# A change to a kernel

A Trainium2 kernel in raw Bass. Each change is traced through the code before it is run; then its result is given, and at the end why.

## The inputs

From the reference program:

~~~python
D_MODEL = 1024
BATCH = 1
SEQ = 1024
DEPTH = 1
D_MIX = D_MODEL
D_SGU = D_MIX // 2
SGU_GROUPS = 4
SGU_GROUP_DIM = D_SGU // SGU_GROUPS
CHUNK = 128
N_HEADS = 8
HEAD_DIM = (D_MIX - D_SGU) // N_HEADS
N_KV_HEADS = 2
GQA_GROUP = N_HEADS // N_KV_HEADS
ROT_DIM = HEAD_DIM // 4
ROPE_THETA = 500000.0
IDX_HEADS = 8
IDX_DIM = 64
TOPK_MAX = 256
Q_BLOCK = 128
D_FF = 4 * D_MODEL
EPS = 1e-6
COL_SIZES = (D_SGU, D_SGU,
             N_HEADS * HEAD_DIM,
             N_KV_HEADS * HEAD_DIM,
             N_KV_HEADS * HEAD_DIM,
             IDX_HEADS * IDX_DIM,
             IDX_DIM,
             IDX_HEADS)
D_IN = sum(COL_SIZES)
_first_inputs = first_inputs
_narrow_inputs = first_inputs
RWKV_WIDTH = D_MODEL // 2
RWKV_HEAD = 64
RWKV_HEADS = RWKV_WIDTH // RWKV_HEAD
DECAY_LORA = 64
AAA_LORA = 64
GATE_LORA = 128
LNX_EPS = 64e-5
DECAY_SCALE = math.exp(-0.5)
SSM_WIDTH = D_MODEL // 2
SSM_GROUP = 16
SSM_GROUPS = SSM_WIDTH // SSM_GROUP
SSM_STATE = 64
def setup_inputs(seed=0):
    out = dict(first_inputs(seed))
    for name, value in second_inputs(seed + 1).items():
        if name != "x":
            out[name + "_2"] = value
    return out
def setup_inputs(seed=0):
    import zlib
    import numpy as np
    out = dict(_drawn_inputs(seed))
    spreads = {}
    factors = {}
    for name, (base, spread) in spreads.items():
        noise = np.random.default_rng([zlib.crc32(name.encode()), seed]).standard_normal(out[name].shape)
        drawn = base * np.exp(spread * noise) if base else spread * noise
        out[name] = __import__('jax').numpy.asarray(drawn.astype(out[name].dtype))
    for name, factor in factors.items():
        out[name] = (out[name] * factor).astype(out[name].dtype)
    return out
~~~

## The kernel

This version passes the check below. Parts that the changes do not touch are left out, as marked.

~~~python
from contextlib import ExitStack
import numpy as np
import concourse.bass as bass
from concourse import mybir
P = 128
S = 1024
D = 1024
HALF = 512
KT = D // P
NT = S // P
D_SGU = 512
HEADS = 8
# ... lines 13 to 61 left out
        self.sem = nc.alloc_semaphore(name) if ctx is None else ctx.enter_context(nc.semaphore(name))
# ... lines 63 to 66 left out
    def __init__(self, of, base, every=1):
        self.sem, self.of, self.base, self.every = of.sem, of, base, every
    def at(self, count):
        return self.of.n + self.base + self.every * count
class Core:
# ... lines 72 to 99 left out
        self.dve_done = self.flag("dve_done")
# ... lines 101 to 116 left out
    def shared_flag(self, name):
        if name not in self.shared:
            self.shared[name] = Signal(self.nc, self.ctx, name)
        return self.shared[name]
# ... lines 121 to 151 left out
    sem, value = chain
# ... lines 153 to 159 left out
    dve.tensor_tensor(out=low[:, k, :], in0=x[:, k, :], in1=high[:, k, :].bitcast(F32), op=ALU.subtract) \
        .then_inc(K.tile_split.sem, 1)
def prefetch(sp, K, after, used0, total):
    if after is None:
        return
    weights, cols = after
    for last in range(total - RING, total):
        slot = last % RING
        sp.wait_ge(K.slab_used.sem, used0 + RING + last + 1)
        sp.dma_start(K.ring[:, slot, 0:cols], weights[slot]).then_inc(K.slab_loaded[slot].sem, 16)
def rms_norm(nc, K, ctx, src, tiles, out, gain, bias=None, add=None, size=None, eps="eps",
             side=None, store=None):
    size = size or tiles * P
    with ExitStack() as ctx:
        sq = K.sbuf(ctx, "squares", [P, 2, S])
        odd = K.sbuf(ctx, "odd_squares", [P, S])
        root = K.sbuf(ctx, "root", [P, S])
        pairs = tiles // 2
# ... lines 178 to 184 stand in the diff
                    if side:
                        sp.dma_start(side[0], side[1]).then_inc(K.load_done.sem, 16)
                        K.load_done.n += 16
                        sp.wait_ge(K.load_done.sem, K.load_done.n)
                    if store is not None:
                        for t in range(tiles):
                            sp.wait_ge(K.scaled.sem, scaled0 + t + 1)
                            sp.dma_start(store[:, t, :], out[:, t, :]).then_inc(K.store_done.sem, 16)
                        K.store_done.n += 16 * tiles
                        sp.wait_ge(K.store_done.sem, K.store_done.n)
            @block.scalar
            def _(act):
                for p in range(pairs):
                    if p >= 2:
                        act.wait_ge(K.sq_used.sem, used0 + p - 1)
                    act.activation(sq[:, p % 2, :], src[:, 2 * p, :], ACT.Square).then_inc(K.sq_ready.sem, 1)
                act.wait_ge(K.sq_used.sem, used0 + pairs)
                act.activation(root[:], K.psum[:, 4:6, :], ACT.Ln, scale=1.0 / size, bias=K.col(eps)) \
# ... lines 203 to 232 left out
                    to = src if add is not None else out
                    dve.scalar_tensor_tensor(out=to[:, t, :], in0=src[:, t, :], scalar=gain(t), in1=root[:],
                                             op0=ALU.mult, op1=ALU.mult).then_inc(K.scaled.sem, 1)
                    if add is not None and t % 2 == 0:
                        dve.wait_ge(K.scaled.sem, scaled0 + t + 1)
                        dve.tensor_tensor(out=out[:, t, :], in0=src[:, t, :], in1=add[:, t, :], op=ALU.add)
            if add is not None:
                @block.gpsimd
                def _(pool):
                    for t in range(1, tiles, 2):
                        pool.wait_ge(K.scaled.sem, scaled0 + t + 1)
                        pool.tensor_tensor(out=out[:, t, :], in0=src[:, t, :], in1=add[:, t, :], op=ALU.add)
    K.sq_ready.n += pairs
    K.odd_ready.n += pairs
    K.pair_summed.n += pairs
    K.sq_used.n += pairs
    K.root_ready.n += 1
    K.scale_ready.n += 1
# ... lines 251 to 257 stand in the diff
                sp.dma_start(to, of).then_inc(K.load_done.sem, 16)
                K.load_done.n += 16
            sp.wait_ge(K.load_done.sem, K.load_done.n)
TWO_PI_1 = 6.28125
TWO_PI_2 = float(np.float32(np.frombuffer(np.array(
    [np.frombuffer(np.float32(2 * np.pi - 6.28125).tobytes(), np.uint32)[0] & 0xFFFFF000],
    np.uint32).tobytes(), np.float32)[0]))
TWO_PI_3 = float(2 * np.pi - 6.28125 - TWO_PI_2)
MAGIC = 12582912.0
PI_IN = 3.1415925
def reduce_angle(dve, c, out, turns, angle, shift):
    c(dve.tensor_scalar(turns, angle, float(1 / (2 * np.pi)), shift, op0=ALU.mult, op1=ALU.add))
    c(dve.tensor_scalar(turns, turns, MAGIC, None, op0=ALU.add))
    c(dve.tensor_scalar(turns, turns, -MAGIC, None, op0=ALU.add))
    c(dve.scalar_tensor_tensor(out=out, in0=turns, scalar=-TWO_PI_1, in1=angle, op0=ALU.mult, op1=ALU.add))
    c(dve.scalar_tensor_tensor(out=out, in0=turns, scalar=-TWO_PI_2, in1=out, op0=ALU.mult, op1=ALU.add))
    c(dve.scalar_tensor_tensor(out=out, in0=turns, scalar=-TWO_PI_3, in1=out, op0=ALU.mult, op1=ALU.add))
    if shift:
        c(dve.tensor_scalar(out, out, float(shift * 2 * np.pi), None, op0=ALU.add))
    c(dve.tensor_scalar(out, out, PI_IN, -PI_IN, op0=ALU.min, op1=ALU.max))
def opening(nc, K, x, of, cos, sin, room, w_val):
# ... lines 279 to 281 left out
    with ExitStack() as ctx:
# ... lines 283 to 287 left out
        other_sign, step_of_row = (K.sbuf(ctx, name, [P, 1]) for name in ("sign_of_partner", "signed_step_of_row"))
        rows_again = turns[0:16, 0:P]
        rows_ready, step_ready = (K.flag(n).sem for n in ("rows_again_ready", "step_of_row_ready"))
        landed = [K.shared_flag(f"landed_{n}") for n in range(4)]
        landed0 = [f.n for f in landed]
        row_kept, w_val_landed = K.shared_flag("mod_row_kept"), K.shared_flag("w_val_landed")
        slab_added = K.shared_flag("mod_slab_added")
        used0, loaded0, load0 = K.slab_used.n + RING, [f.n for f in K.slab_loaded], K.load_done.n
        sq0, sq_used0, root0, dve0, act0, pe0 = (f.n for f in (K.sq_ready, K.sq_used, K.root_ready, K.dve_done,
                                                               K.act_done, K.pe_done))
        _, after = K.turn_of_ring()
        by_pe = [s for s in range(FIRST_BY_PE, LATER) if (s - FIRST_BY_PE) % 2 == 0 or s > FIRST_BY_PE + 2 * (ALTERNATE - 1)]
        by_dve = [s for s in range(LATER) if s not in by_pe]
        at = {}
        def wait_emptied(eng, s):
            if s in by_pe:
                eng.wait_ge(K.slab_used.sem, used0 + by_pe.index(s) + 1)
            else:
# ... lines 306 to 312 stand in the diff
                sp.dma_start(K.consts[:], K.dram["consts"]).then_inc(K.setup.sem, 16)
                sp.dma_start(pos_i[:], K.dram["positions"].broadcast_to([P, S])).then_inc(K.load_done.sem, 16)
                for half in range(2):
                    tiles = slice(4 * half, 4 * half + 4)
                    sp.dma_start(x[:, tiles, :], of[:, tiles, :]).then_inc(landed[half].sem, 16)
                for s in range(LATER):
                    if s >= RING:
                        wait_emptied(sp, s - RING)
                    sp.dma_start(K.ring[:, s % RING, :], K.dram["w_ada"][s]).then_inc(K.slab_loaded[s % RING].sem, 16)
                sp.dma_start(w_val, K.dram["w_val"]).then_inc(w_val_landed.sem, 16)
                weights, cols = after
                for slot in range(RING):
                    wait_emptied(sp, LATER - RING + slot)
                    sp.dma_start(K.ring[:, slot, 0:cols], weights[slot]).then_inc(K.slab_loaded[slot].sem, 16)
            @block.tensor
            def _(pe):
                def add_to_row(standing, moving, first, last):
                    for h in range(2):
# ... lines 331 to 455 left out
SCORED = [7, 6, 5, 4, 3, 2]
# ... lines 457 to 473 left out
def rotate_and_score(nc, K, x, parts, rot, cos, sin, packed, partner, score, val, w_idx, w_val, bits):
# ... lines 475 to 479 left out
    ahead, after = K.turn_of_ring()
    assert ahead
    steps = [(b, h) for b in SCORED for h in range(HEADS)]
    wide = HEADS * len([b for b in SCORED if b >= 4])
    pairs_by_tile = [sum(n for (t, _), n in PAIRS_BEFORE.items() if t == tile) for tile in range(N)]
    assert 2 * sum(pairs_by_tile) == len(steps)
    with ExitStack() as ctx:
# ... lines 487 to 491 left out
        landed = [K.shared_flag(f"landed_{n}") for n in range(4)]
        landed0 = [f.n for f in landed]
        mod_added, values_made, values_copied = K.shared_flag("mod_added"), K.pe_done, K.dve_done
        high0, split0, tile0, xhigh0, kept0 = K.slab_high.n, K.slab_split.n, K.tile_split.n, K.tile_high.n, K.acc_free.n + 2
        (rows_packed, swapped, times_sin, times_cos, rotated, scores_ready, relu_done, score_added, causal_done) = (
            K.flag(n).sem for n in ("rot_rows_packed", "rot_swapped", "rot_times_sin", "rot_times_cos", "rotated",
                                    "scores_ready", "relu_done", "score_added", "causal_done"))
        unpacked = K.shared_flag("rot_unpacked")
        unpacked0 = unpacked.n
        def two(bank):
            return psum[:, bank:bank + 2, :].rearrange("p b f -> p (b f)")
        def wait_used(eng, t):
            eng.wait_ge(K.slab_used.sem, used0 + t + 1)
        def wait_unpacked(eng, tiles):
            eng.wait_ge(unpacked.sem, unpacked0 + 32 * tiles)
        def first_bank(i):
            return 4 + 2 * (i % 2) if i < wide else 4 + i % 4
        def dots(i):
            n = (steps[i][0] + 1) * P
            return two(first_bank(i))[:, 0:n] if i < wide else psum[:, first_bank(i), 0:n]
# ... lines 512 to 518 stand in the diff
                    sp.wait_ge(K.slab_split.sem, split0 + t - RING + 1)
                    sp.dma_start(K.ring[:, t % RING, :], weights[t]).then_inc(K.slab_loaded[t % RING].sem, 16)
                def load_mod(q):
                    if q < FIRST_BY_RING:
                        if q >= 4:
                            sp.wait_ge(mod_added.sem, mod_added.n + q - 3)
                        sp.dma_start(slots[q % 4], K.dram["w_ada"][2 * KT + q]).then_inc(landed[q % 4].sem, 16)
                        return
                    slot = 2 + (q - FIRST_BY_RING) % 2
                    if q < FIRST_BY_RING + 2:
                        sp.wait_ge(K.slab_split.sem, split0 + RING + slot + 1)
                    else:
                        sp.wait_ge(mod_added.sem, mod_added.n + q - 1)
                    sp.dma_start(K.ring[:, slot, :], K.dram["w_ada"][2 * KT + q]).then_inc(K.slab_loaded[slot].sem, 16)
                for q in range(4):
                    load_mod(q)
                load(RING)
                asked = 4
# ... lines 537 to 547 left out
            def _(pe):
# ... lines 549 to 562 left out
                pe.wait_ge(K.shared_flag("w_val_landed").sem, K.shared_flag("w_val_landed").n)
# ... lines 564 to 620 left out
            def _(pool):
# ... lines 622 to 633 left out
                            at = 2 * TURN * n + h * TURN
                            pool.dma_start(rot[h * HD:h * HD + TURN, t, :], packed[at:at + TURN, :]).then_inc(unpacked.sem, 16)
                def mask_own(b, fill, wait_for):
                    if wait_for:
                        pool.wait_ge(score_added, wait_for)
                    own = score[:, score_at(b) + b * P:score_at(b + 1)]
                    pool.affine_select(out=own, in_=own, pattern=[[-1, P]], compare_op=ALU.is_ge, fill=fill,
                                       base=0, channel_multiplier=1).then_inc(causal_done, 1)
                for bit in range(31):
                    pool.memset(bits[:, 0, bit:bit + 1], (2 << bit) - 1)
                    pool.memset(bits[:, 1, bit:bit + 1], 1 << bit)
                for g, tiles in enumerate(GROUPS):
                    for t in tiles:
                        pack(t)
                    unpack(g)
                pool.memset(score[:, 0:score_at(2)], 0.0).then_inc(causal_done, 1)
                pool.wait_ge(causal_done, 1)
                for b in (0, 1):
# ... lines 652 to 657 stand in the diff
                    dve.wait_ge(K.slab_high.sem, high0 + t + 1)
                    dve.tensor_tensor(out=w_low[:, t % 2, :], in0=K.ring[:, t % RING, :],
                                      in1=w_high[:, t % 2, :].bitcast(F32), op=ALU.subtract).then_inc(K.slab_split.sem, 1)
                def rotate(g):
                    tiles = GROUPS[g]
                    rows, other = slice(0, 2 * TURN * len(tiles)), partner
                    dve.wait_ge(rows_packed, 32 * (tiles[-1] + 1))
                    dve.stream_shuffle(other[rows], packed[rows, :], PARTNER).then_inc(swapped, 1)
                    dve.wait_ge(swapped, g + 1)
                    dve.tensor_tensor(out=packed[rows, :], in0=packed[rows, :], in1=cos[rows, :], op=ALU.mult).then_inc(times_cos, 1)
                    dve.tensor_tensor(out=other[rows], in0=other[rows], in1=sin[rows, :], op=ALU.mult).then_inc(times_sin, 1)
                    dve.wait_ge(times_cos, g + 1)
                    dve.wait_ge(times_sin, g + 1)
                    dve.tensor_tensor(out=packed[rows, :], in0=packed[rows, :], in1=other[rows], op=ALU.subtract).then_inc(rotated, 1)
                def copy_values(n):
                    dve.wait_ge(values_made.sem, values_made.n + n + 1)
                    dve.tensor_copy(val[:, n, :], psum[:, 4 + n % 4, 0:P])
                    dve.tensor_scalar(w_idx[:, n, :], psum[:, 4 + n % 4, P:P + HEADS], HEADS ** -0.5, None,
# ... lines 676 to 741 left out
def select_and_gate(nc, K, parts, merged, score, bits, rot, found, cos, sin, packed):
    high, low = parts
    zu = merged[:, 0:4, :]
    TILES = len(SCORED)
# ... lines 746 to 748 left out
    LEFT = (SCORED[NARROW] + 1) * P >> (FOLDS - 1)
    ours, theirs = slice(SIGNED, TILES), slice(0, SIGNED)
    slabs = 2 * RING
    ahead, after = K.turn_of_ring()
    assert ahead
    with ExitStack() as ctx:
# ... lines 755 to 769 left out
        w = K.sbuf(ctx, "w_spatial", [P, 4, P])
        bias = K.sbuf(ctx, "b_spatial", [P, 4, P])
        ms = K.sbuf(ctx, "mean_squares", [P, NT, 4])
        marks = K.sbuf(ctx, "marks", [P, (SCORED[NARROW] + 1) * P])[:]
        partner = K.sbuf(ctx, "rot_partners", [P, S])
        mixed = [rot[:, 2 + m // 2, m % 2 * HALF:(m % 2 + 1) * HALF] for m in range(4)] * 2
        mixed[6:8] = [merged[:, 4, m * HALF:(m + 1) * HALF] for m in range(2)]
        gated_squares = [rot[:, o, :] for o in GATED_SQUARES]
        gated_squared = K.sq_ready
        scrap = mixed[0]
        used0, loaded0, load0 = K.slab_used.n, [f.n for f in K.slab_loaded], K.load_done.n
        pool0, pe0 = K.pool_done.n, K.pe_done.n
        mod_made = K.shared_flag("mod_added")
        (slab_rounded, slab_split, token_ready, token_gelued, gate_gelued, squared, mean_made, power_set, inverted, normed, mask_made,
         mix_ready, mix_biased, test_made, signs_counted, narrow_folded, rows_packed, rotated) = (K.flag(n).sem for n in (
             "gate_slab_rounded", "gate_slab_split", "token_ready", "token_gelued", "gate_gelued", "gate_squared", "gate_mean",
             "minus_half_set", "gate_inverted", "gate_normed", "gate_mask_made", "mix_ready", "mix_biased", "test_made",
             "signs_counted", "narrow_folded", "last_rot_rows_packed", "last_rows_rotated"))
# ... lines 788 to 798 stand in the diff
                        sp.dma_start(packed[at:at + TURN, :], rot[of:of + TURN, t, :]).then_inc(rows_packed, 16)
                        for u in range(2):
                            sp.dma_start(partner[at + 8 * u:at + 8 * u + 8, :], rot[of + 8 - 8 * u:of + 16 - 8 * u, t, :]) \
                                .then_inc(rows_packed, 16)
                for s in range(RING, slabs):
                    sp.wait_ge(K.slab_used.sem, used0 + s + 1)
                    sp.dma_start(K.ring[:, s % RING, :], K.dram["w_u"][s - RING]) \
                        .then_inc(K.slab_loaded[s % RING].sem, 16)
                prefetch(sp, K, after, used0, slabs)
                sp.wait_ge(rotated, 3)
                for n, t in enumerate(LAST_ROTATED):
                    for h in range(2):
                        at = (2 * n + h) * TURN
                        sp.dma_start(rot[h * HD:h * HD + TURN, t, :], packed[at:at + TURN, :]).then_inc(unpacked.sem, 16)
            @block.tensor
            def _(pe):
                def tokens(n, k, first, last):
                    slot, cols, at = k // 2, slice(k % 2 * D_SGU, (k % 2 + 1) * D_SGU), slice(n * P, (n + 1) * P)
# ... lines 817 to 895 left out
            def _(act):
# ... lines 897 to 922 left out
                def count_signs(i):
                    act.wait_ge(test_made, i + 1)
                    for j in range(SIGNED):
                        b = SCORED[j]
# ... lines 927 to 951 left out
            def _(pool):
                def fold_narrow(i):
                    b, before = SCORED[NARROW], FOLDS * folded.index(i)
# ... lines 955 to 1030 left out
            def _(dve):
# ... lines 1032 to 1043 left out
                def keys(j):
                    b = SCORED[j]
                    return score[:, score_at(b):score_at(b + 1)]
                def count_above(j, limit, op=ALU.is_ge):
                    if counted[j % 2]:
                        c.wait(counted[j % 2])
                    counted[j % 2] = c.step(dve.tensor_scalar(
                        above[:, j % 2, 0:(SCORED[j] + 1) * P], keys(j), limit, None, op0=op, op1=ALU.add,
# ... lines 1052 to 1091 left out
                for j in range(SIGNED):
                    limit = (SCORED[j] + 1) * P - 2 * TOPK + 1.0
# ... lines 1094 to 1149 left out
def attend(nc, K, rot, val, never, found, out, gated):
    LOGITS, TURNED, VALUES = 4, 2, 0
    COPIES, SUMS = 4, 4
    order = [1] + SCORED + [0]
# ... lines 1154 to 1168 left out
    with ExitStack() as ctx:
# ... lines 1170 to 1202 left out
            return (turned[:, (i // HEADS) % 2, k:k + width, u % 2, u // 2, :],
                    psum[:, TURNED + n % 2, 0:width * P].rearrange("p (k t) -> p k t", t=P))
        def copies_of(i, who):
            if not 0 <= i < len(steps):
                return []
            return [n for n in range(bank_of[(i, 0)], last_bank[i] + 1) if copier(n) == who]
        def logit_banks(i):
            if i < HEADS:
                return [LOGITS + 2 * (i % 2)]
            if steps[i][0] < 4:
                return [LOGITS + i % 4]
            return [LOGITS + 2 * (i % 2), LOGITS + 2 * (i % 2) + 1]
        bank_user, masked_first = {}, []
        for i in range(len(steps)):
            masked_first.append(max([bank_user.get(bank, -1) + 1 for bank in logit_banks(i)]))
            bank_user.update((bank, i) for bank in logit_banks(i))
        def wait_turned(eng, n):
            i = banks[n][0]
# ... lines 1221 to 1227 stand in the diff
                    half = gated[:, 3, h * HALF:(h + 1) * HALF]
                    pool.tensor_tensor(out=half, in0=out[:, 0, h * HALF:(h + 1) * HALF], in1=half, op=ALU.mult) \
                        .then_inc(K.pool_done.sem, 1)
                pool.memset(power[:], -0.5).then_inc(power_set, 1)
                for t in range(4):
                    if t == 3:
                        pool.wait_ge(gated_squared.sem, gated_squared.n + 1)
                    pool.tensor_scalar(gated[:, t, :], gated[:, t, :], K.col("g_out_sgu", t), None, op0=ALU.mult) \
                        .then_inc(gain_taken, 1)
                pool.wait_ge(gated_rooted.sem, gated_rooted.n + 2)
                for t in range(4):
                    pool.wait_ge(gain_taken, t + 1)
                    pool.tensor_tensor(out=gated[:, t, :], in0=gated[:, t, :], in1=gated_root, op=ALU.mult) \
                        .then_inc(gated_normed.sem, 1)
                pool.wait_ge(power_set, 1)
                for a in range(NT):
                    m = ms[:, a % 2:a % 2 + 1]
                    pool.wait_ge(mean_made, a + 1)
                    pool.tensor_tensor(out=m, in0=m, in1=power[:], op=ALU.pow).then_inc(inverted, 1)
            @block.tensor
            def _(pe):
# ... lines 1249 to 1309 left out
                for name in ("rot_unpacked", "rot_last_unpacked"):
                    pe.wait_ge(K.shared_flag(name).sem, K.shared_flag(name).n)
# ... lines 1312 to 1376 left out
            def _(dve):
# ... lines 1378 to 1380 left out
                def select(j, part):
                    s, n = never[:, score_at(SCORED[j]):score_at(SCORED[j] + 1)], (SCORED[j] + 1) * P
# ... lines 1383 to 1397 left out
                def mask(i):
                    b, u = steps[i]
                    a, n = i // HEADS, (b + 1) * P
                    if u == 0 and b in SCORED:
# ... lines 1402 to 1435 left out
                for i in range(len(steps) + 10):
# ... lines 1437 to 1444 left out
                    if i // HEADS < len(SCORED):
# ... lines 1446 to 1457 left out
def mix_and_ffn(nc, K, x_twin, room_twin, hid_twin, weights, x_from, w_up, w_down, gain, bias, first, x_dram, kept, out=None):
# ... lines 1459 to 1461 left out
    ahead, after = K.turn_of_ring()
# ... lines 1463 to 1503 left out
    with ExitStack() as ctx:
# ... lines 1505 to 1544 left out
        mix_squared, mix_added, residual_late = (K.shared_flag(n) for n in ("mix_squared", "mix_added", "residual_late"))
        (product, kept_by_act, relus_done, hidden_made, h_made, h_shifted, t_made, x_stored, w_added_up, seeded, c_made,
         t_hid, early_added, sq_made, acc_added, sq_summed, summed, log_made, root_made, tmp_made, added, stored, scaled) = (
            K.shared_flag(f"ffn_{n}") for n in (
# ... lines 1549 to 1551 left out
        p1_stored, weights_in, hidden_in, h11_stored = (
            [K.shared_flag(f"ffn_{n}_{b}") for b in range(many)]
# ... lines 1554 to 1601 left out
                return tiles(pairs, 8 + j - begin[X3_1])
            return sq_down[j % 4]
        def taken_first(j):
            if first and begin[X3_1] <= j < begin[Y_0E]:
                return None
            if first and begin[Y_0E] <= j < begin[Y_0E] + 4:
                return j - 4 - KT
            deep = 2 if first and j < begin[Y_0A] else 4
            return j - deep if j >= deep else None
        def wait_record(eng, i):
            if i >= 2:
                wait(eng, record_stored[i % 2], 32 * (i // 2))
        def w_high(n):
            return parts_operand[:, (n % 2) * KT * P:(n % 2 + 1) * KT * P]
        def w_low(n):
            return parts_operand[:, (2 + n % 2) * KT * P:(3 + n % 2) * KT * P]
        def down_weights(n):
            at = 2 * HALF if steps[n][0] == "p65" else 0
# ... lines 1620 to 1626 stand in the diff
                    slot = n % RING
                    wait(sp, w_split, n - RING + 1)
                    if n < MIX:
                        sp.dma_start(K.ring[:, slot, :], weights[n % KT]).then_inc(K.slab_loaded[slot].sem, 16)
                        return
                    m = n - MIX
                    sp.dma_start(K.ring[:, slot, 0:HALF], w_up[max(m - 1, 0)][:, HALF:2 * HALF]) \
                        .then_inc(K.slab_loaded[slot].sem, 16)
                    sp.dma_start(K.ring[:, slot, HALF:2 * HALF], w_up[min(m, PAIRS - 1)][:, 0:HALF]) \
                        .then_inc(K.slab_loaded[slot].sem, 16)
                def keep_x(h):
                    if first:
                        wait(sp, added, KT * (h + 1))
                    else:
                        wait(sp, added, KT * (h + 1))
                    sp.dma_start(x_kept[:, :, halves[h]], x[:, :, halves[h]]).then_inc(x_stored.sem, 16)
                def load_raw(i):
                    if i >= 2:
# ... lines 1645 to 2662 left out
def shift_and_features(nc, K, normed, h, parts, parts_dram, decay_dram, gate_dram, mag, s5_dram):
# ... lines 2664 to 2673 left out
    ahead, after = K.turn_of_ring()
# ... lines 2675 to 2692 left out
    with ExitStack() as ctx:
# ... lines 2694 to 2725 left out
        win_turned, lag_made, stage_copied, skip_added, stage_stored, made_stored = (K.shared_flag(n) for n in (
            "s5_turned", "s5_lag_made", "s5_copied", "s5_skip_added", "s5_stage_stored", "s5_stored"))
        table_stored = K.shared_flag("s5_table_stored")
# ... lines 2729 to 2734 left out
        early = [K.shared_flag(f"landed_{g}") for g in range(2)]
        late = [K.shared_flag(f"landed_{2 + g}") for g in range(2)]
        decay_stored = K.shared_flag("decay_stored")
        gates_stored = [K.shared_flag(f"gate_stored_{g}") for g in ("even", "odd")]
        early0, late0, gates0 = ([f.n for f in x] for x in (early, late, gates_stored))
        def room_of(n):
            if n < 2:
                return 4 - 4 * n
            j, i = (n - 2) // 3, (n - 2) % 3
            return 1 + 3 * (j % 2) + i
        def at(g):
            return slice(g * HALF, (g + 1) * HALF)
        def rkv(j, g):
            base = 1 + 3 * (j % 2)
            return [zm[:, base + i, at(g)] for i in range(3)]
        def stage(t):
            return zm[:, t % 2, :]
        def banks(n):
            return psum[:, 2 * (n % 2):2 * (n % 2) + 2, :]
        def wait_used(eng, n):
            eng.wait_ge(K.slab_used.sem, used0 + n + 1)
        def wait_mixed(eng, n):
            eng.wait_ge(K.posted.sem, mixed0 + n + 1)
# ... lines 2758 to 2764 stand in the diff
                def done(event, ins):
                    assert c.step(ins) == dve_at[event]
                    c.wait()
                def split_w(n):
                    dve.wait_ge(K.slab_loaded[n % RING].sem, loaded0[n % RING] + 16 * (n // RING + 1))
                    if n >= 2:
                        wait_used(dve, n - 2)
                    split(dve, (K.slab_high.sem, high0 + n + 1), K.ring[:, n % RING, :], w_high[:, n % 2, :],
                          w_low[:, n % 2, :]).then_inc(K.slab_split.sem, 1)
                def mix(n):
                    t, to = SHIFT_ORDER[n], zm[:, room_of(n), 1:S]
                    dve.wait_ge(K.acc_free.sem, free0 + n + 1)
                    dve.scalar_tensor_tensor(out=to, in0=banks(n).rearrange("p b f -> p (b f)")[:, 0:S - 1],
                                             scalar=K.col("mu", t), in1=to, op0=ALU.mult, op1=ALU.add) \
                        .then_inc(K.posted.sem, 1)
                def rates_and_run(j, g):
                    k = rkv(j, g)[1]
                    wait_mixed(dve, 3 + 3 * j)
# ... lines 2783 to 2792 left out
                    done(("before", j, g), dve.tensor_tensor(out=tmp[:, g, :], in0=run[:, g, :], in1=rate[:, g, :],
                                                             op=ALU.subtract))
# ... lines 2795 to 3228 left out
                    act.wait_ge(dve_sem, dve_at["before", j, g])
# ... lines 3230 to 3303 left out
def rwkv_chunks(nc, K, parts_dram, con, decay, y, bonus, gate, room, more_room, u_tokens, u_dram):
    H, LEVELS = HEADS, 4
    TURNS = 4
    with ExitStack() as ctx:
# ... lines 3308 to 3325 left out
        first_ends = K.shared_flag("landed_0")
# ... lines 3327 to 3352 left out
        psum = K.psum
        ROWS = (slice(0, HD), slice(HD, P))
        QUADRANTS = ((0, 0), (1, 1), (0, 1), (1, 0))
        def flat(x):
            return x.rearrange("p a d -> p (a d)")
        def by_odd(x):
            return x.rearrange("p (j o) t -> p o j t", o=2)
        def two_banks(bank):
            return psum[:, bank:bank + 2, 0:WT * CH]
        def lower(i):
            return con[:, 5 + i, :].bitcast(U32).unsqueeze(1).broadcast_to([P, H, CH])
        def upper(i):
            return con[:, 11 + i, :].bitcast(U32).unsqueeze(1).broadcast_to([P, H, CH])
        def bank_heads(bank, n=HD):
            return psum[:, bank, :].rearrange("p (h t) -> p h t", t=n)
        def tokens(n):
            return slice(n * P, (n + 1) * P)
        def chunk(c):
# ... lines 3371 to 3377 stand in the diff
                sp.dma_start(parts[:, 0, BETA_END:], parts_dram[0, :, BETA_END:]).then_inc(first_ends.sem, 16)
                for n in range(1, NT):
                    if n >= 2:
                        sp.wait_ge(rho_made, n - 1)
                    sp.dma_start(parts[:, n % 2], parts_dram[n]).then_inc(loaded[n % 2], 16)
                    if n == 1:
                        sp.dma_start(u_dram, u_tokens).then_inc(K.store_done.sem, 16)
                sp.wait_ge(K.store_done.sem, K.store_done.n + 16)
                for odd in range(2):
                    sp.wait_ge(loaded[odd], 16 * (NT // 2))
            @block.tensor
            def _(pe):
                def pair(n, rows, first, j, c):
                    at = (2 * j + c) * P
                    return parts[rows, n % 2, first:first + 2].rearrange("p c j t -> p (c j t)")[:, at:at + P]
                def beta(n, rows, j, c):
                    at = 2 * j * P + (c + 1) * CH
                    return parts[rows, n % 2, BETA:BETA + 2].rearrange("p c j t -> p (c j t)")[:, at:at + CH]
# ... lines 3396 to 3924 left out
                        off_diagonal(n + 1)
    first_ends.n += 16
    K.store_done.n += 16
BLOCK = 8
PW = BLOCK + 1
N_MASKS = (N_R - S) // P
def u2_tokens(nc, K, parts, room, con, decay, decay_dram):
    high, low = parts
    used0, loaded0 = K.slab_used.n, [f.n for f in K.slab_loaded]
    ahead, after = K.turn_of_ring()
    assert ahead and WT == RING
    with ExitStack() as ctx:
        K.sbuf(ctx, "gates_under_way", [P, 2 * S - 18 * CH])
        w_high = K.sbuf(ctx, "u_weight_high", [P, WT, KT * P], F32R)
        K.sbuf(ctx, "table_under_way", [P, 7, S])
        w_low = K.sbuf(ctx, "u_weight_low", [P, WT, KT * P], F32R)
        gates_stored = [K.shared_flag(f"gate_stored_{g}") for g in ("even", "odd")]
        table_stored = K.shared_flag("s5_table_stored")
# ... lines 3943 to 3949 stand in the diff
                chunk_decay = decay_dram.rearrange("k (j o) c -> o k j c", o=2)
                for f in gates_stored:
                    sp.wait_ge(f.sem, f.n)
                for half, rows in enumerate((slice(0, HD), slice(HD, P))):
                    for at, to in ((0, 2 - 2 * half), (2, 2 * half), (4, 4)):
                        many = 2 if at < 4 else N_MASKS - 4
                        sp.dma_start(con[rows, to:to + many], masks[rows, at:at + many, half * CH:(half + 1) * CH]) \
                            .then_inc(K.load_done.sem, 16)
                    sp.dma_start(decay[rows], chunk_decay[half]).then_inc(K.load_done.sem, 16)
                prefetch(sp, K, after, used0, WT)
                sp.wait_ge(table_stored.sem, table_stored.n + 16)
                sp.wait_ge(K.load_done.sem, load0 + 128)
            @block.vector
            def _(dve):
                for n in range(WT):
                    dve.wait_ge(K.slab_loaded[n].sem, loaded0[n] + 16)
                for k in range(KT):
                    at = slice(k * P, (k + 1) * P)
# ... lines 3968 to 4002 left out
def rwkv_output(nc, K, out, y, parts, g_a, gate_dram, s5, s5_dram, u_dram):
    N, B = KT, BLOCK
    _, table, q, win_t, toeplitz = s5
    win_dram, table_dram, q_dram, lag_dram = s5_dram
    weights = K.dram["w_rwkv_proj"]
    high, low = parts
    psum = K.psum
    used0, loaded0 = K.slab_used.n + RING, [f.n for f in K.slab_loaded]
    high0, split0, tile0, xhigh0 = K.slab_high.n, K.slab_split.n, K.tile_split.n, K.tile_high.n
    free0, gated0, load0, pool0 = K.acc_free.n + 2, K.posted.n + 2, K.load_done.n, K.pool_done.n
    ahead, after = K.turn_of_ring()
    assert ahead
    LOADS = 2 + 2 * B
    with ExitStack() as ctx:
        w_high = K.sbuf(ctx, "weight_high", [P, 2, WT * P], F32R)
        w_low = K.sbuf(ctx, "weight_low", [P, 2, WT * P], F32R)
        landed = [K.shared_flag(f"landed_{n}") for n in range(4)]
        landed0 = [f.n for f in landed]
        def banks(n):
# ... lines 4022 to 4028 stand in the diff
                    tiles = slice(4 * half, 4 * half + 4)
                    sp.dma_start(g_a[:, tiles, :], gate_dram[tiles].rearrange("t p s -> p t s")).then_inc(landed[half].sem, 16)
                for n in range(RING, N):
                    sp.wait_ge(K.slab_split.sem, split0 + n - RING + 1)
                    sp.dma_start(K.ring[:, n % RING, 0:WT * P], weights[n]).then_inc(K.slab_loaded[n % RING].sem, 16)
                sp.wait_ge(K.pool_done.sem, pool0 + 1)
                lag = lag_dram.rearrange("p g n (s f) -> p g (n s) f", f=P)
                for m in range(B):
                    for g in range(2):
                        sp.dma_start(toeplitz[16 * m:16 * m + 16, g, :, (B - 1 - m) * 16:], lag[:, g, :, 0:(m + 1) * 16]) \
                            .then_inc(K.load_done.sem, 16)
                sp.dma_start(win_t, win_dram.rearrange("p o n (s f) -> p o (n s) f", f=P)).then_inc(K.load_done.sem, 16)
                sp.wait_ge(K.tile_split.sem, tile0 + WT)
                sp.dma_start(y[:].rearrange("p t s -> p (t s)"), u_dram).then_inc(K.load_done.sem, 16)
                sp.dma_start(table, table_dram).then_inc(landed[2].sem, 16)
                sp.dma_start(q, q_dram).then_inc(landed[3].sem, 16)
                prefetch(sp, K, after, K.slab_used.n, N)
                sp.wait_ge(K.load_done.sem, load0 + 16 * LOADS)
# ... lines 4047 to 4098 left out
        f.n += many
    for n in range(N):
        K.slab_loaded[n % RING].n += 16
def ssm_blocks(nc, K, s5, u, y):
    mag, table, q, win_t, toeplitz = s5
    N, B, QUADS = SSM_TILES, BLOCK, SSM_TILES // 4
    psum = K.psum
    with ExitStack() as ctx:
        u_t = K.sbuf(ctx, "u_by_block", [P, 2, N, P])
        t = K.sbuf(ctx, "turned_inputs", [P, 4, 4, P])
        run = K.sbuf(ctx, "scanned", [P, 2, 4, P])
        x = K.sbuf(ctx, "states", [P, 2, 2, 4, P])
        y_tok = K.sbuf(ctx, "y_by_token", [P, 2, B, 4, 2, 16])
        idle = K.sbuf(ctx, "idle", [P, 1])
        (u_turned, u_copied, v_ready, out_ready, out_copied, y_turned, y_made) = (K.flag(n).sem for n in (
            "u_turned", "u_turned_copied", "state_inputs_ready", "outputs_ready", "outputs_copied", "outputs_turned",
            "ssm_y_made"))
        at = {}
# ... lines 4117 to 4123 stand in the diff
                for b in range(2):
                    ready = c.step(dve.memset(x[:, b, :, :, 0:1], 0.0))
                for four in range(QUADS):
                    tiles = slice(4 * four, 4 * four + 4)
                    er, ei = table[:, 0, tiles, :], table[:, 1, tiles, :]
                    if four == 0:
                        dve.wait_ge(table_landed.sem, table_landed.n + 16)
                    dve.wait_ge(v_ready, four + 1)
                    v_re, v_im = (psum[:, 2 * (four % 2) + o, :].rearrange("p (s f) -> p s f", s=4) for o in range(2))
                    for m, (v, e) in enumerate(((v_re, er), (v_im, ei), (v_im, er), (v_re, ei))):
                        if four:
                            c.wait(at["states", four - 1, 1])
                        c.step(dve.tensor_tensor(out=t[:, m], in0=v, in1=e, op=ALU.mult))
                    at["turned", four] = c.n
                    c.wait(c.n - 2)
                    c.step(dve.tensor_tensor(out=t[:, 0], in0=t[:, 0], in1=t[:, 1], op=ALU.add))
                    c.wait(c.n - 1)
                    c.step(dve.tensor_tensor(out=t[:, 2], in0=t[:, 2], in1=t[:, 3], op=ALU.subtract))
# ... lines 4142 to 4260 left out
def combine(nc, K, ya, yb, ys, gate, gate_dram):
# ... lines 4262 to 4264 left out
    high0, split0, xhigh0, tile0 = K.slab_high.n, K.slab_split.n, K.tile_high.n, K.tile_split.n
    loaded0 = [f.n for f in K.slab_loaded]
    landed = [K.shared_flag(f"landed_{n}") for n in range(4)]
    landed0 = [f.n for f in landed]
    psum = K.psum
    weights = [K.dram["w_glu"][n // 2 + KT * (n % 2)] for n in range(N)]
    ahead, after = K.turn_of_ring()
    assert ahead
    def bias(t, half):
        return K.col("b_glu", t + half * KT)
    def halves(x):
        return x.rearrange("p (b f) -> p b f", b=2)
    with ExitStack() as ctx:
        stage = K.sbuf(ctx, "sigmoid", [P, 2, S])
        w_high = K.sbuf(ctx, "weight_high", [P, 2, width], F32R)
        w_low = K.sbuf(ctx, "weight_low", [P, 2, width], F32R)
        high, low = K.pair(ctx, "ys", [P, WT, S])
        gated, mixed, half_ready, half_passed = (K.flag(n).sem for n in (
# ... lines 4283 to 4289 stand in the diff
                    sp.dma_start(gate[:, 2 * q:2 * q + 2, :], gate_dram[:, 2 * q:2 * q + 2, :]).then_inc(landed[q].sem, 16)
                load_gate(0)
                for n in range(RING, N):
                    if n % 2 == 0 and n < RING + 6:
                        load_gate((n - RING) // 2 + 1)
                    sp.wait_ge(K.slab_split.sem, split0 + n - RING + 1)
                    sp.dma_start(K.ring[:, n % RING, 0:width], weights[n]).then_inc(K.slab_loaded[n % RING].sem, 16)
                prefetch(sp, K, after, used0, N)
            @block.tensor
            def _(pe):
                def product(n, h, k, left, x, first, last):
                    return pe.matmul(acc(n)[:, h, :], left[:, n % 2, k * P:(k + 1) * P], x[:, k, h * HALF:(h + 1) * HALF],
                                     start=first, stop=last)
                def slab(n):
                    if n >= ACCS:
                        pe.wait_ge(K.acc_free.sem, accfree0 + n - ACCS + 1)
                    pe.wait_ge(K.slab_split.sem, split0 + n + 1)
                    for k in range(WT):
# ... lines 4308 to 4399 left out
def build(nc, dram):
    with ExitStack() as ctx:
        K = Core(nc, ctx, dram)
        full, narrow = KT * P, WT * P
        K.ring_order = [
            (dram["w_ada"], full), ([dram["w_rot"][t] for t in ROT_ORDER], full), (dram["w_v"], full),
            (dram["w_out"], full), ([dram["w_shift"][t] for t in SHIFT_ORDER], full), (dram["w_u2"], full),
            (dram["w_rwkv_proj"], narrow), ([dram["w_glu"][n // 2 + KT * (n % 2)] for n in range(2 * KT)], narrow),
            (dram["w_out2"], full),
        ]
        K.passing = []
        x_t = dram["x"].rearrange("(t p) s -> p t s", p=P)
        merged, merged_operand = K.twin(ctx, "merged", [P, KT, S])
        with ExitStack() as proj:
# ... lines 4414 to 4418 left out
            found = K.sbuf(proj, "found_bits", [P, len(SCORED)], I32)
# ... lines 4420 to 4557 left out
        block = (r // (2 * n) == c // (2 * n)) & (r // n == c // n + 1)
# ... lines 4559 to 4594 left out
~~~

## The check

Each version is built for the chip and then run in the instruction-level simulator with its race detector on. The run must end, and the outputs must be finite and agree with the reference within bounds. A version can fail by a data race, a semaphore race, a deadlock, NaN or inf, wrong values, a read of memory that it has not written, or a refusal by the build. The simulator fills memory that was never written with NaN and refuses most reads of bytes that still belong to an earlier tile.

## Change 1, to the kernel above

~~~diff
--- before.py
+++ after.py
@@ -178,7 +178,7 @@
         odd0, pair0 = K.odd_ready.n, K.pair_summed.n
         sq0, used0, root0, scale0, scaled0 = (K.sq_ready.n, K.sq_used.n, K.root_ready.n,
                                               K.scale_ready.n, K.scaled.n)
-        with nc.Block() as block:
+        with nc.Block(no_gpsimd_drain=True) as block:
             if side or store is not None:
                 @block.sync
                 def _(sp):
@@ -251,7 +251,7 @@
     K.scaled.n += tiles
     K.act_done.n += tiles if bias is not None else 0
 def move(nc, K, pairs):
-    with nc.Block() as block:
+    with nc.Block(no_gpsimd_drain=True) as block:
         @block.sync
         def _(sp):
             for to, of in pairs:
@@ -306,7 +306,7 @@
                 eng.wait_ge(slab_added.sem, by_dve.index(s) + 1)
         def wait_slab(eng, s):
             eng.wait_ge(K.slab_loaded[s % RING].sem, loaded0[s % RING] + 16 * (s // RING + 1))
-        with nc.Block() as block:
+        with nc.Block(no_gpsimd_drain=True) as block:
             @block.sync
             def _(sp):
                 sp.dma_start(K.cols[:], K.dram["cols"]).then_inc(K.setup.sem, 16)
@@ -512,7 +512,7 @@
         def relu(i):
             n = (steps[i][0] + 1) * P
             return rot[:, N - 2 + i % 2, 0:n] if i < wide else rot[:, N - 1, i % 2 * HALF:i % 2 * HALF + n]
-        with nc.Block() as block:
+        with nc.Block(no_gpsimd_drain=True) as block:
             @block.sync
             def _(sp):
                 def load(t):
@@ -652,6 +652,7 @@
                     mask_own(b, AWAY, 0)
                 for a, b in enumerate(SCORED):
                     mask_own(b, FAR, HEADS * (a + 1))
+                pool.wait_ge(causal_done, 3 + len(SCORED))
             @block.vector
             def _(dve):
                 def split_w(t):
@@ -788,11 +789,12 @@
         unpacked, turned_rows = K.shared_flag("rot_last_unpacked"), slice(0, 2 * TURN * len(LAST_ROTATED))
         def half_of(t, part):
             return part[:, t // 2, (t % 2) * HALF:(t % 2 + 1) * HALF]
-        with nc.Block() as block:
+        with nc.Block(no_gpsimd_drain=True) as block:
             @block.sync
             def _(sp):
                 sp.dma_start(w[:], K.dram["w_spatial"]).then_inc(K.load_done.sem, 16)
                 sp.dma_start(bias[:], K.dram["b_spatial"].broadcast_to([P, 4, P])).then_inc(K.load_done.sem, 16)
+                sp.wait_ge(K.shared_flag("rot_unpacked").sem, K.shared_flag("rot_unpacked").n)
                 for n, t in enumerate(LAST_ROTATED):
                     for h in range(2):
                         at, of = (2 * n + h) * TURN, h * HD
@@ -1221,7 +1223,7 @@
             eng.wait_ge(p_turned, n + 1)
             if i >= 2 * HEADS:
                 eng.wait_ge(pv_ready, i // HEADS - 1)
-        with nc.Block() as block:
+        with nc.Block(no_gpsimd_drain=True) as block:
             @block.gpsimd
             def _(pool):
                 for h in range(2):
@@ -1620,7 +1622,7 @@
             return w_raw[n % 3][:, at:at + 2 * HALF]
         def residual(h, t):
             return x[:, t, halves[h]]
-        with nc.Block() as block:
+        with nc.Block(no_gpsimd_drain=True) as block:
             @block.sync
             def _(sp):
                 def load(n):
@@ -2758,7 +2760,7 @@
         def steps_of(n):
             j, i = (n - 4) // 3, (n - 4) % 3
             return (j, i) if n >= 4 and j < WT else (None, None)
-        with nc.Block() as block:
+        with nc.Block(no_gpsimd_drain=True) as block:
             @block.vector
             def _(dve):
                 c = Chain(dve, K.dve_done)
@@ -3371,7 +3373,7 @@
             return slice(c * CH, (c + 1) * CH)
         def per_head(x):
             return x.unsqueeze(2).broadcast_to([P, WT, P])
-        with nc.Block() as block:
+        with nc.Block(no_gpsimd_drain=True) as block:
             @block.sync
             def _(sp):
                 sp.dma_start(parts[:, 0, 0:BETA_END], parts_dram[0, :, 0:BETA_END]).then_inc(loaded_even, 16)
@@ -3943,7 +3945,7 @@
         load0 = K.load_done.n
         stage = room[:, 0:WT, :].rearrange("p t (n m c) -> p (t n) m c", m=BLOCK, c=16)
         high0, split0, ready0, copied0 = K.slab_high.n, K.slab_split.n, K.pe_done.n, K.act_done.n
-        with nc.Block() as block:
+        with nc.Block(no_gpsimd_drain=True) as block:
             @block.sync
             def _(sp):
                 masks = K.dram["r_consts"][:, 0:N_R - S].rearrange("p (k t) -> p k t", t=P)
@@ -4022,7 +4024,7 @@
             return psum[:, 2 * (n % 2):2 * (n % 2) + 2, :]
         def wait_used(eng, n):
             eng.wait_ge(K.slab_used.sem, used0 + n + 1)
-        with nc.Block() as block:
+        with nc.Block(no_gpsimd_drain=True) as block:
             @block.sync
             def _(sp):
                 for half in range(2):
@@ -4117,7 +4119,7 @@
         table_landed, q_landed = K.shared_flag("landed_2"), K.shared_flag("landed_3")
         def fours(x):
             return x.rearrange("p s f -> p (s f)")
-        with nc.Block() as block:
+        with nc.Block(no_gpsimd_drain=True) as block:
             @block.vector
             def _(dve):
                 c = Chain(dve, K.dve_done)
@@ -4283,7 +4285,7 @@
             "glu_gated", "glu_mixed", "last_half_ready", "last_half_passed"))
         def acc(n):
             return psum[:, 2 * (n % ACCS):2 * (n % ACCS) + 2, :]
-        with nc.Block() as block:
+        with nc.Block(no_gpsimd_drain=True) as block:
             @block.sync
             def _(sp):
                 def load_gate(q):
~~~

### Trace

1. Hunks in order.
- `rms_norm`: Block gains `no_gpsimd_drain=True`. Pool part: the `add` loop on `out`.
- `move`: same flag; only SP is in the block.
- `opening`: same flag; SP loads, `K.ring`, `mod_slab_added`.
- `rotate_and_score`: same flag. Pool handles `packed`, `rot`, `bits`, `score`; semaphores `causal_done`, `rot_unpacked`.
- `rotate_and_score`, end of Pool: new `pool.wait_ge(causal_done, 3 + len(SCORED))`.
- `select_and_gate`: same flag, plus a new SP wait on `rot_unpacked` before the DMAs into `packed` and `partner`.
- `attend`: same flag; Pool handles `gated`, `power`, `ms`.
- `mix_and_ffn`, `shift_and_features`, `rwkv_chunks`, `u2_tokens`, `rwkv_output`, `ssm_blocks`, `combine`: same flag only.
No shape, bank, slot or tile size changes, so no space sum is needed.

2. What the flag takes away. By its name, the Pool engine no longer drains at block end; the other engines are not named. The Trainium skill's PSUM page says a sequencer instruction waits only for earlier instructions to be dispatched, and that a drain waits for the engine to go fully idle. So a Pool write whose completion nobody waits for can still be under way when the next block starts. Each printed Pool stream has to be examined for its tail.

3. Count of the new Pool wait. `causal_done` gets 1 from `pool.memset(score[:, 0:score_at(2)], 0.0)`, 2 from `for b in (0, 1): mask_own(b, AWAY, 0)`, and 6 from the loop over `SCORED = [7, 6, 5, 4, 3, 2]`. The total is 9, and `3 + len(SCORED)` is 9. Could it hang? The first masks wait for nothing of `score_added`. For a = 0, b = 7 the wait is `score_added >= 8`; for a = 2, b = 5 it is 24; for a = 5, b = 2 it is 48. `steps` has 6 * 8 = 48 entries, so 48 is the number of scored steps. These waits existed before and the old stream had to pass them. The new wait asks only for increments of instructions already issued by the same queue, so it is met after the last affine_select. `causal_done` comes from `K.flag(n).sem` and is compared from zero already by `pool.wait_ge(causal_done, 1)`. No hang.

4. Does the wait at 9 close `score`? All writes of `score` by Pool carry an increment of `causal_done`, and all nine are required. Pool reaches the end of its block after the last of them. `select_and_gate` reads `score[:, score_at(b):score_at(b + 1)]` only after the block boundary. Closed.

5. Does anything in that block stay open through `bits`? The 62 memsets `pool.memset(bits[:, 0, bit:bit + 1], (2 << bit) - 1)` and its twin carry no increment. They precede nine incremented instructions on the same Pool queue. The GPSIMD page states that each Q7 core finishes its share of N before starting N+1, and that an instruction's completion needs all eight cores. When the later memset and selects have completed on all eight cores, each core has finished its earlier shares, including the `bits` memsets. The wait for 9 therefore covers them.

6. The Pool DMAs of `unpack`. `pool.dma_start(rot[h * HD:h * HD + TURN, t, :], packed[at:at + TURN, :]).then_inc(unpacked.sem, 16)` reads `packed` and writes `rot`. Pool itself does not wait for them at the end. In the next block SP issues `sp.dma_start(packed[at:at + TURN, :], rot[of:of + TURN, t, :])`, which overwrites `packed`: a write after read against an SWDGE transfer. The DMA page says different DMAs are not ordered except by the full completion count. The new line `sp.wait_ge(K.shared_flag("rot_unpacked").sem, K.shared_flag("rot_unpacked").n)` stands before these DMAs. The two DMAs before it go to `w` and `bias`, not to `packed`.

7. Is the value right? `unpacked0 = unpacked.n` is taken at the start of `rotate_and_score`, and `wait_unpacked` uses `unpacked0 + 32 * tiles`. In `attend`, PE waits for the same flag at its `.n` as full completion, which presupposes the count was raised on the host side after `rotate_and_score`. The raising line is left out, but `select_and_gate` changes a different signal, `rot_last_unpacked`, so the place for the raise is the end of `rotate_and_score`. With it, the SP wait is the full total, and it closes step 6.

8. Other writers of `rot` in `select_and_gate`: `mixed = [rot[:, 2 + m // 2, ...]` is tiles 2 and 3, and `gated_squares` uses more. Could an unpack DMA still be writing rows there? Only SP got the new wait. Scoring reads its operands on PE, and the helper `wait_unpacked(eng, tiles)` exists for readers of unpacked rows; tiles overwritten as scratch must be dead after that reading, while tiles kept for attention are guarded by PE's own wait in `attend`. The PE lines calling the helper and the contents of `GROUPS` are left out. This stays a small open risk.

9. `attend`, Pool tail. `gated_normed` is raised by each of four multiplies, `pool_done` by the two halves, `inverted` by each of eight pow instructions. `pool.wait_ge(gain_taken, t + 1)` and `pool.wait_ge(power_set, 1)` close the same-engine dependences of the `gated_root` multiplies on the gain multiplies and of the pow on `power`. Every write bears a semaphore; `ms` is awaited through `inverted`, whose consumer lines are left out. `power` is last read by the pow that raises `inverted` to 8, so a waiter for 8 also covers its release.

10. `rms_norm` with `add`. Pool's `pool.tensor_tensor(out=out[:, t, :], in0=src[:, t, :], in1=add[:, t, :], op=ALU.add)` has no increment. For tiles = 8 the last is t = 7, after `scaled0 + 8`. With the drain gone, a reader of `out[:, 7, :]` in the next block would be unordered. This is a real race if any call passes `add`. Any calls would lie in lines left out of the print. `mix_and_ffn` carries its own squares, sums, log, root, `added` and `scaled` signals and a `residual`, so norm plus residual is done there; that speaks for this branch being unused, without proving it.

11. `move`, and the printed engine streams in `u2_tokens` and `rwkv_chunks`: SP waits for its stores and most of its loads, for example `sp.wait_ge(K.load_done.sem, load0 + 128)`. In `rwkv_output`, SP waits for `pool0 + 1` before filling `toeplitz`, so that Pool clear is ordered by semaphore. The Pool part of the FFN function is left out and cannot be judged.

12. Weighing. Two places where a printed Pool stream left unguarded work, `score` with `bits` and the SWDGE reads of `packed`, each receive a wait whose count agrees. The riskiest new access is SP's write of `packed` against the late unpack, closed by the `rot_unpacked` wait. The leftover risk is a data race, through `rms_norm`'s `add` branch or an unseen Pool tail. The forecast is a pass.

Verdict before the run: it passes the check (chance of passing: 73 in 100).

### Result

The version passed the check. It also gave the right result on a Trainium2 chip.

## Why change 1 passed

A near version failed with a data race:

~~~text
RaceCondition: Single-core race (core 0)
READ(score) without proper synchronization with prior op WRITE(score) which is Pool instruction #103, but this READ is only synchronized with Pool instructions through #99.
Prior Instruction I-1437 :  PL TensorScalarAffineSelect out=[dt.float32@score_set+4480:[[4608, 128], [1, 128]]] in=[R[Pool_val_-15305063_1438], dt.float32@score_set+4480:[[4608, 128], [1, 128]]] base=0 pattern=[[-1, 128]] channel_multiplier=1 compare_op=AluOpType.is_ge fill_value=nan  update:S[causal_done]++1
[cut]
~~~

From that version to this one:

~~~diff
--- before.py
+++ after.py
@@ -653,4 +653,5 @@
                 for a, b in enumerate(SCORED):
                     mask_own(b, FAR, HEADS * (a + 1))
+                pool.wait_ge(causal_done, 3 + len(SCORED))
             @block.vector
             def _(dve):
@@ -794,4 +795,5 @@
                 sp.dma_start(w[:], K.dram["w_spatial"]).then_inc(K.load_done.sem, 16)
                 sp.dma_start(bias[:], K.dram["b_spatial"].broadcast_to([P, 4, P])).then_inc(K.load_done.sem, 16)
+                sp.wait_ge(K.shared_flag("rot_unpacked").sem, K.shared_flag("rot_unpacked").n)
                 for n, t in enumerate(LAST_ROTATED):
                     for h in range(2):
~~~

The riskiest place is the end of Pool's stream in `rotate_and_score`. With `nc.Block(no_gpsimd_drain=True)`, the block end no longer drains Pool, and Pool's `FAR` selects on `score` would have no waiter there. The Trainium skill on PSUM says that a sequencer instruction waits only for earlier work to be dispatched, while a drain waits for the engine to go idle. `pool.wait_ge(causal_done, 3 + len(SCORED))` replaces that drain: one memset, two `AWAY` masks and six `FAR` masks give nine increments, and the wait asks for 9.

The near version lacks this line. Its message names an affine_select, Pool #103, writing `score_set+4480`, and a READ ordered only through Pool #99. Row length 4608 less 128 is 4480, the diagonal part of block 7, which is the first of the six `FAR` masks. The reader's line is cut; it is likely a `keys(j)` read in `select_and_gate`. In the kernel before the change, the default Pool drain at block end protected it.

The added `rot_unpacked` wait likewise stands before SP's writes of `packed`, which the unpack DMAs read. A version with only one of the two waits was not run. The deciding rule, that `score` must not be read until a waited increment or drain covers Pool's write, comes from the message; the drain's meaning comes from the skill page.

The trace in hindsight. The forecast was right. Steps 3 and 4 decided it: 1 + 2 + 6 = 9 equals `3 + len(SCORED)`, and all nine Pool writes of `score` are counted. Step 7 inferred the raise of `rot_unpacked` from left-out lines, and step 10 guessed that the `add` branch of `rms_norm` is unused. Steps 8, 9 and 11 also left parts open. The pass shows that the simulator met no race at any of these places in this build; if the `add` branch is called, its tail is ordered some other way. The correct chip result supports this without proving every ordering.

To carry over. When a block's Pool drain is dropped, list every Pool read, Pool write and Pool-issued DMA still open at block end, and find the full-count wait or drain that stands before the next block's conflicting access to the same bytes.
